# A change to a kernel

A Trainium2 kernel in Tile. Each change is traced through the code before it is run; then its result is given, and at the end why.

## The inputs

From the reference program:

~~~python
D_MODEL = 1024
BATCH = 1
SEQ = 256
DEPTH = 2
CTX_LEN = 256
GRID_W = 64
EPS = 1e-6
MLSTM_HEADS = 4
MLSTM_HEAD_DIM = D_MODEL // 8
MLSTM_WIDTH = MLSTM_HEADS * MLSTM_HEAD_DIM
MLSTM_CHUNK = 128
FORGET_BIAS = 4.0
SGU_GROUPS = 4
SGU_WIDTH = D_MODEL // 4
SGU_CHUNK = 128
CONV_WIDTH = D_MODEL // 4
CONV_K = 31
MIX_WIDTH = MLSTM_WIDTH + SGU_WIDTH + CONV_WIDTH
FFN_HIDDEN = int(math.ceil(8 * D_MODEL / 3 / 256)) * 256
Q_OFF = 0
K_OFF = MLSTM_WIDTH
V_OFF = 2 * MLSTM_WIDTH
O_OFF = 3 * MLSTM_WIDTH
GATE_OFF = 4 * MLSTM_WIDTH
SGU_OFF = GATE_OFF + 4 * MLSTM_HEADS
CONV_OFF = SGU_OFF + 2 * SGU_WIDTH
IN_COLS = CONV_OFF + 2 * CONV_WIDTH
HEAD_DIM = 64
N_HEADS = D_MODEL // HEAD_DIM
HEADS_A = N_HEADS // 2
HEADS_B = N_HEADS - HEADS_A
GQA_GROUP = 4
KV_A = HEADS_A // GQA_GROUP
KV_B = HEADS_B // GQA_GROUP
WINDOW = 128
Q_BLOCK = 128
HEADS_C = D_MODEL // (2 * HEAD_DIM)
FFN_HIDDEN_2 = ((8 * D_MODEL // 3 + 255) // 256) * 256
ROPE_THETA = 10000.0
NEG_INF = -1e30
def setup_inputs(seed=0):
    out = dict(first_inputs(seed))
    for name, value in second_inputs(seed + 1).items():
        if name != "x":
            out[name + "_2"] = value
    return out
def setup_inputs(seed=0):
    import zlib
    import numpy as np
    out = dict(_drawn_inputs(seed))
    spreads = {}
    factors = {'norm1_g': 5.265,
     'mlstm_g': 8.0,
     'sgu_ln_g': 8.0,
     'sgu_ln_b': 8.0,
     'sgu_b': 8.0,
     'conv_b': 8.0,
     'conv_ln_g': 8.0,
     'conv_ln_b': 8.0,
     'norm2_g': 6.511,
     'final_g': 2.76,
     'norm_mix_w_2': 8.0,
     'norm_ffn_w_2': 6.717,
     'ev_qn_a_2': 8.0,
     'ev_kn_a_2': 8.0,
     'ev_qn_b_2': 8.0,
     'ev_kn_b_2': 8.0,
     'ev_sink_a_2': 8.0,
     'od_qn_2': 8.0,
     'od_kn_2': 8.0,
     'od_lq1_2': 64.0,
     'od_lk1_2': 64.0,
     'od_lq2_2': 4.819,
     'od_lk2_2': 53.261,
     'od_subln_2': 64.0}
    for name, (base, spread) in spreads.items():
        noise = np.random.default_rng([zlib.crc32(name.encode()), seed]).standard_normal(out[name].shape)
        drawn = base * np.exp(spread * noise) if base else spread * noise
        out[name] = __import__('jax').numpy.asarray(drawn.astype(out[name].dtype))
    for name, factor in factors.items():
        out[name] = (out[name] * factor).astype(out[name].dtype)
    return out
~~~

## The kernel

This version passes the check below. Parts that the changes do not touch are left out, as marked.

~~~python
import math
from contextlib import ExitStack
import numpy as np
import concourse.bass as bass
import concourse.tile as tile
from concourse import mybir
F32 = mybir.dt.float32
F32R = mybir.dt.float32r
I32 = mybir.dt.int32
AF = mybir.ActivationFunctionType
ALU = mybir.AluOpType
AX = mybir.AxisListType
PSUM = bass.MemoryType.PSUM
D = 1024
KT = 8
T = 512
EPS = 1e-6
HID = 2816
HT = 22
HALF = 11
NEG = -1e30
CTX = (0, 256)
LAT = (256, 512)
ALL = (0, 512)
PV = {}
# ... lines 26 to 30 left out
NPV = _off
RV = {"bv": (0, 512), "bs": (512, 256), "slg": (768, 256), "slb": (1024, 256)}
NRV = 1280
# ... lines 34 to 36 left out
CS = {"ident": (0, 128), "mf": (128, 128), "mb": (256, 128)}
NCS = 384
CG = {"sel": (0, 512), "reset": (512, 512)}
NCG = 1024
GN = {(0, 0, 1): 0, (0, 1, 1): 1, (0, 0, 2): 2, (0, 1, 2): 3, "final": 4,
      (1, 0, 1): 5, (1, 1, 1): 6, (1, 0, 2): 7, (1, 1, 2): 8}
IN1 = ["gates", "k0", "k1", "k2", "k3", "q0", "q1", "q2", "q3", "V0", "V1", "a0", "g0", "a1", "g1", "u0", "u1", "S0",
       "o0", "o1", "o2", "o3"]
LOW = 300
LOWC = 600
HSB = 3
LOWN = 300
SMM = 0
STOP = 2
TAIL = 2
HEAD = 2
PTACT = True
MANUAL = False
LATE = 4
RATE = {"ev": 0.6, "evo": 1.5, "od": 1.8}
RS = 2
START = (5, 6)
PE_C = [1, 3, 4]
PACE = {"m1": 1.5, "o": 0.5, "f00": 5.0, "d00": 4.0, "f01": 1.5, "d01": 1.0, "f10": 1.0, "d10": 1.0}
DO = lambda names: [("do", t) for t in names.split()]
PLAN = [DO("a0 g0") + [("low", LOWC, "conv", 0)] + DO("a1 g1") + [("low", LOWC, "conv", 1)] + DO("S0") + [("low", LOWN, "sgu_norm")]
        + DO("k2 k3 q0 q1 q2 q3 V0 V1") + [("low", LOW, "mods")]
        + [("step", 0, 0, True, True, True)] + DO("u0") + [("step", 1, 1, True, True, True)] + DO("u1")
        + [("low", LOWN, "sgu_mix", 0), ("low", LOWN, "sgu_mix", 1), ("low", LOWN, "conv_norm"), ("step", 1, 0, False, True, True)]
        + DO("o0") + [("step", 0, 1, False, True, True)] + DO("o1") + [("step", 2, 0, False, True, True)]
        + DO("o2 o3") + [("post", 1), ("post", 0), ("step", 3, 1, False, True, True), ("split",)]
        + [("step", 3, 0, False, False, True), ("step", 2, 1, False, False, True), ("post", 3), ("post", 2), ("out",)],
        DO("k2 k3 q0 q1 q2 q3 V0 V1") + [("step", 0, 0, True, True, False)] + DO("a0") + [("step", 1, 1, True, True, False)] + DO("g0")
        + [("step", 1, 0, False, True, False)] + DO("a1") + [("step", 0, 1, False, True, False)] + DO("g1") + [("conv", 0)] + DO("o0 o1")
        + [("step", 2, 0, False, True, True)] + DO("o2 o3") + [("conv", 1), ("step", 3, 1, False, True, True)] + DO("u0 u1")
        + [("step", 3, 0, False, False, True)] + DO("S0") + [("step", 2, 1, False, False, True), ("conv_norm",), ("sgu_norm",),
        ("sgu_mix", 0), ("sgu_mix", 1), ("post", 3), ("post", 2)]]
EV = ["k", "v", "qa0", "qa1", "qb0", "qb1"]
OD = ["k0", "q0", "k1", "q1", "k2", "q2", "k3", "q3", "v0", "v1", "v2", "v3"]
class Net:
    def __init__(self, ctx, tc, i, o, dbg=None):
        self.tc, self.nc, self.i, self.o, self.dbg = tc, tc.nc, i, o, dbg or {}
        nc = self.nc
        self.glob = ctx.enter_context(tc.tile_pool(name="glob", bufs=1))
        self.wp = ctx.enter_context(tc.tile_pool(name="wp", bufs=3))
        self.mp = ctx.enter_context(tc.tile_pool(name="mp", bufs=2))
        self.np_ = ctx.enter_context(tc.tile_pool(name="np", bufs=2))
        self.ps = ctx.enter_context(tc.tile_pool(name="ps", bufs=3, space=PSUM))
# ... lines 85 to 90 left out
        self.cols = g.tile([128, 4 * KT], F32, name="cols")
        nc.sync.dma_start(out=self.cols, in_=i["ccol"])
        nc.scalar.activation(out=self.cols, in_=self.cols, func=AF.Silu)
        self.cst = g.tile([128, NCS], F32, name="cst")
        nc.sync.dma_start(out=self.cst, in_=i["cst"])
        self.ident = self.C("ident")
        self.gn = g.tile([128, 9, KT], F32, name="gn")
        nc.sync.dma_start(out=self.gn, in_=i["gn"])
        self.mb_t = g.tile([128, 4, 48], F32, name="modb")
        nc.sync.dma_start(out=self.mb_t, in_=i["modb"])
        self.cv = [None, None]
        self.xT = [g.tile([128, T], F32, name=f"xT{k}") for k in range(KT)]
        self.ones = g.tile([128, 128], F32, name="ones")
        nc.vector.memset(self.ones, 1.0)
        self.aH = [g.tile([128, T], F32R, name=f"aH{k}") for k in range(KT)]
        self.aL = [g.tile([128, T], F32R, name=f"aL{k}") for k in range(KT)]
    def C(self, name):
        o, w = CS[name]
        return self.cst[:, o:o + w]
    def cvec(self, b, s):
        nc = self.nc
        t = self.cv[s] = self.mp.tile([128, D], F32, tag="cv", name=f"cv{b}{s}")
        nc.sync.dma_start(out=t, in_=self.i["cvec"][2 * b + s:2 * b + s + 1, :].to_broadcast([128, D]))
        nc.scalar.activation(out=t, in_=t, func=AF.Silu)
    def cvecs(self, b):
        for s in range(2):
            self.cvec(b, s)
    def mod_new(self, b, l):
        self.mod[b, l] = self.glob.tile([128, 2, 48], F32, name=f"mod{b}{l}")
        for w in (1, 2):
            self.modA[b, l, w] = self.glob.tile([128, 2, KT], F32, name=f"modA{b}{l}{w}")
    def mod_gain(self, b, l, c, s):
        wh = 1 if c == 1 else 2
        self.nc.vector.scalar_tensor_tensor(out=self.modA[b, l, wh][:, s, :], in0=self.mvec(b, l, c, s), scalar=1.0,
                                            in1=self.gn[:, GN[b, l, wh], :], op0=ALU.add, op1=ALU.mult)
    def mod_tile(self, b, l, j, streams, w=None):
        nc = self.nc
        m = self.mod[b, l]
        if w is None:
            w = self.mp.tile([128, D], F32, tag="mw", bufs=2, name=f"mw{b}{l}{j}")
        nc.sync.dma_start(out=w, in_=self.i["modw"][b, l, j])
        for s in streams:
            junk = self.mp.tile([128, D], mybir.dt.bfloat16, tag="junk", bufs=1, name="junk")
# ... lines 134 to 139 left out
    def mods_pe(self, c, room, pr, pm, between=None):
        nc = self.nc
        for k in range(KT):
            if between is not None:
                between(k)
            w = room()
            nc.sync.dma_start(out=w, in_=self.i["modn"][PE_C.index(c), k])
            for h in range(2):
                nc.tensor.matmul(out=pr[32 * h:32 * h + 2, :], lhsT=self.cols[:, 2 * k:2 * k + 2], rhs=w[:, 512 * h:512 * h + 512],
                                 start=k == 0, stop=k == KT - 1)
        row = room()
        for h in range(2):
            nc.scalar.copy(out=row[0:2, 512 * h:512 * h + 512], in_=pr[32 * h:32 * h + 2, :])
        for j in range(KT):
            nc.tensor.transpose(out=pm[:, 2 * j:2 * j + 2], in_=row[0:2, 128 * j:128 * j + 128], identity=self.ident[0:2, 0:2])
        m = self.mod[0, 0][:, :, 8 * c:8 * c + 8]
        nc.vector.tensor_tensor(out=m, in0=pm[:, 0:16].rearrange("p (j s) -> p s j", s=2),
                                in1=self.mb_t[:, 0, 8 * c:8 * c + 8].unsqueeze(1).to_broadcast([128, 2, KT]), op=ALU.add)
        if c in (1, 4):
            wh = 1 if c == 1 else 2
            gn = self.gn[:, GN[0, 0, wh], :].unsqueeze(1).to_broadcast([128, 2, KT])
            nc.vector.scalar_tensor_tensor(out=self.modA[0, 0, wh], in0=m, scalar=1.0, in1=gn, op0=ALU.add, op1=ALU.mult)
    def start(self):
        nc = self.nc
        with ExitStack() as ctx:
            mf = ctx.enter_context(self.tc.tile_pool(name="mf", bufs=4))
            pp = ctx.enter_context(self.tc.tile_pool(name="nps", bufs=1, space=PSUM))
            pc, pb, pr, pm = [pp.tile([128, T], F32, name=n) for n in ("npc", "npb", "pr", "pm")]
            self.cvec(0, 1)
            self.cvec(0, 0)
            acc = None
            for k in range(KT):
                nc.sync.dma_start(out=self.xT[k], in_=self.i["xT"][:, k, :])
                sq = mf.tile([128, T], F32, tag="sq", name="sq")
                nc.scalar.activation(out=sq, in_=self.xT[k], func=AF.Square)
                if acc is None:
                    acc = sq
                elif k < KT - 1:
                    a2 = mf.tile([128, T], F32, tag="sqa", name="sqa")
                    nc.vector.tensor_tensor(out=a2, in0=acc, in1=sq, op=ALU.add)
                    acc = a2
            def between(k):
                if k == RS:
                    self.rstd_rows([acc, sq], T, 1.0 / D, pc, pb)
                self.mod_tile(0, 0, k, (1, 0), mf.tile([128, D], F32, tag="mw", name=f"mw00{k}"))
                if k in START:
                    self.pre.append(self.weights(self.i["win1"][0][len(self.pre)]))
            self.mods_pe(1, lambda: mf.tile([128, D], F32, tag="mn", name="mn"), pr, pm, between)
            for s, cols in ((1, CTX), (0, LAT)):
                for k in range(KT):
                    self.apply(self.xT, k, cols, self.modA[0, 0, 1][:, s, k:k + 1], self.mod[0, 0][:, s, k:k + 1], pb[:, cols[0]:cols[1]])
    def mod_queue(self, b, l, tiles, streams):
        for j in tiles:
            self.bg.append((len(streams), lambda j=j: self.mod_tile(b, l, j, streams), (b, l, j // 8)))
    def work(self, n):
        self.credit = min(self.credit + n, 2.0 * n + 4.0)
        while self.bg and self.credit >= self.bg[0][0]:
            c, fn, _ = self.bg.pop(0)
            self.credit -= c
            if self.fence is None or c == 0:
                fn()
            else:
                with self.tc.issue_after(self.fence):
                    fn()
    def need(self, key):
        while any(x[2] == key for x in self.bg):
            self.credit = self.bg[0][0]
            self.work(0.0)
    def mvec(self, b, l, c, s):
        return self.mod[b, l][:, s, 8 * c:8 * c + 8]
    def rsq(self, x, n, scale, alone=False):
        nc = self.nc
        t_ = lambda nm: self.np_.tile([128, 8], F32, tag=nm, name=nm)[:, :n]
# ... lines 213 to 215 left out
        if alone and self.long is not None:
            self.tc.add_manual_dep(r.ins, self.long.name, mybir.DependencyInfo(mybir.DependencyClass.NoSync, mybir.DependencyReason.DATA),
# ... lines 218 to 225 left out
    def rstd_rows(self, sqs, n, scale, pc, pb):
        nc = self.nc
        nt = n // 128
        for t in range(nt):
            for i, sq in enumerate(sqs):
                nc.tensor.matmul(out=pc[:, t:t + 1], lhsT=sq[:, 128 * t:128 * t + 128], rhs=self.ones[:, 0:1],
                                 start=i == 0, stop=i == len(sqs) - 1)
        y = self.rsq(pc[:, :nt], nt, scale, True)
        dg = self.np_.tile([128, T], F32, tag="dg", bufs=1, name="dg")
        for t in range(nt):
            nc.vector.tensor_scalar(out=dg[:, 128 * t:128 * t + 128], in0=self.ident, scalar1=y[:, t:t + 1], scalar2=None, op0=ALU.mult)
        nc.tensor.matmul(out=pb[:, :n], lhsT=self.ones, rhs=dg[:, :n], start=True, stop=True)
    def rstd(self, src, cols, pc, pb):
# ... lines 239 to 242 left out
        for k in range(KT):
            sq = self.np_.tile([128, 256], F32, tag="sq", bufs=3, name="sq")
# ... lines 245 to 249 left out
            else:
                a2 = self.np_.tile([128, 256], F32, tag="sqa", name="sqa")
# ... lines 252 to 254 left out
    def norm(self, src, cols, A, B, room=None):
        nc = self.nc
        c0, c1 = cols
        n = c1 - c0
        with ExitStack() as ctx:
            if room is None:
                pp = ctx.enter_context(self.tc.tile_pool(name="nps", bufs=1, space=PSUM))
                room = lambda nm: pp.tile([128, T], F32, name=nm)
            pc, pb = room("npc"), room("npb")
            self.rstd(src, cols, pc, pb)
            for k in range(KT):
                self.apply(src, k, cols, A[:, k:k + 1], B[:, k:k + 1], pb[:, :n])
    def apply(self, src, k, cols, a, b, pb):
        nc = self.nc
        c0, c1 = cols
        t = self.np_.tile([128, 256], F32, tag="xn", name="xn")[:, :c1 - c0]
        hi, lo = self.aH[k][:, c0:c1], self.aL[k][:, c0:c1]
        nc.vector.scalar_tensor_tensor(out=t, in0=src[k][:, c0:c1], scalar=a, in1=pb, op0=ALU.mult, op1=ALU.mult)
        nc.scalar.activation(out=hi, in_=t, func=AF.Identity, bias=b, scale=1.0)
        self.fence = nc.vector.scalar_tensor_tensor(out=lo, in0=t, scalar=b, in1=hi, op0=ALU.add, op1=ALU.subtract).ins
    def split_plain(self, x, hi, lo):
        self.nc.scalar.copy(out=hi, in_=x)
        self.fence = self.nc.vector.tensor_tensor(out=lo, in0=x, in1=hi, op=ALU.subtract).ins
    def weights(self, src, n=1024):
        nc = self.nc
        pool, tg = self.wsrc[self.wcount % len(self.wsrc)]
        self.wcount += 1
        kw = {} if not tg else {"bufs": 1}
        raw = pool.tile([128, 1024], F32, tag="raw" + tg, name="raw", **kw)
        nc.sync.dma_start(out=raw[:, :n], in_=src)
        hi = pool.tile([128, 1024], F32R, tag="hi" + tg, name="whi", **kw)
        nc.scalar.copy(out=hi[:, :n], in_=raw[:, :n])
        lo = pool.tile([128, 1024], F32R, tag="lo" + tg, name="wlo", **kw)
        nc.vector.tensor_tensor(out=lo[:, :n], in0=raw[:, :n], in1=hi[:, :n], op=ALU.subtract)
        return hi, lo
    def more_weights(self, pool, n):
        self.wsrc = [(self.wp, "")] * 3 + [(pool, f"x{j}") for j in range(n)]
        self.wcount = 0
    def less_weights(self):
        self.wsrc = [(self.wp, "")]
    def mm3(self, out, wh, wl, xh, xl, start, stop):
        mm = self.nc.tensor.matmul
        mm(out=out, lhsT=wh, rhs=xh, start=start, stop=False)
        mm(out=out, lhsT=wh, rhs=xl, start=False, stop=False)
        mm(out=out, lhsT=wl, rhs=xh, start=False, stop=stop)
    def accA(self, outs, ws, xs, cols, first=True, last=True):
        c0, c1 = cols
        H, L = xs
        n = len(H)
        for k in range(n):
            q = slice(128 * k, 128 * k + 128)
            for out, w in zip(outs, ws):
                self.mm3(out, w[0][:, q], w[1][:, q], H[k][:, c0:c1], L[k][:, c0:c1], first and k == 0, last and k == n - 1)
    def accB(self, out, ws, t):
        for k in range(KT):
            w, q = ws[k // 4], slice(256 * (k % 4), 256 * (k % 4) + 256)
            xh, xl = self.aH[k][:, 128 * t:128 * t + 128], self.aL[k][:, 128 * t:128 * t + 128]
            self.mm3(out, xh, xl, w[0][:, q], w[1][:, q], k == 0, k == KT - 1)
    def mm_tile(self, name="mm"):
        return self.ps.tile([128, T], F32, tag="mm", name=name)
    @staticmethod
    def order(n, colsets, head, tail):
        if len(colsets) == 1:
            return [(j, colsets[0]) for j in range(n)]
        out = [(j, c) for c in colsets for j in range(head)]
        out += [(j, ALL) for j in range(head, n - tail)]
        out += [(j, c) for c in colsets for j in range(n - tail, n)]
        return out
    def residual(self, j, ps, cols, gains):
        nc = self.nc
        c0, c1 = cols
        for s, (a, b) in ((1, CTX), (0, LAT)):
            a, b = max(a, c0), min(b, c1)
            if a < b:
                r = nc.vector.scalar_tensor_tensor(out=self.xT[j][:, a:b], in0=ps[:, a - c0:b - c0],
                                                   scalar=gains[s][:, j:j + 1], in1=self.xT[j][:, a:b],
                                                   op0=ALU.mult, op1=ALU.add)
                self.fence = r.ins
    def out_proj(self, src, colsets, gains, pace, after=None):
        ws = {}
        gains = self.gains(gains)
        for j, cols in self.order(KT, colsets, 0, TAIL):
            if j not in ws:
                ws[j] = self.weights(src[j])
            n = cols[1] - cols[0]
            p = self.mm_tile("po")
            self.accA([p[:, :n]], [ws[j]], (self.aH, self.aL), cols)
            self.residual(j, p, cols, gains)
            if after is not None and j == KT - 1 and cols == CTX:
                after()
            self.work(pace)
    def ffn(self, gu, dn, colsets, gains, phase, after=None):
# ... lines 347 to 349 left out
        with self.tc.tile_pool(name="ffn", bufs=1) as fp:
# ... lines 351 to 354 left out
            for hf in range(2):
                tg = "" if both else str(hf) + "_"
                hH = [fp.tile([128, w_h], F32R, tag=f"hH{tg}{i}", name=f"hH{i}") for i in range(HALF)]
                hL = [fp.tile([128, w_h], F32R, tag=f"hL{tg}{i}", name=f"hL{i}") for i in range(HALF)]
                hs.append((hH, hL))
                ws = {}
                for i, cols in self.order(HALF, colsets, HEAD if hf == 0 else 0, 0):
# ... lines 362 to 372 left out
                    sg = fp.tile([128, T], F32, tag="sg", bufs=2, name="sg")
                    nc.scalar.activation(out=sg[:, :n], in_=pg[:, :n], func=AF.Silu)
                    h = fp.tile([128, T], F32, tag="hf", bufs=2, name="hf")
# ... lines 376 to 385 left out
    def down(self, dns, colsets, gains, hs, pace, skew, after=None):
# ... lines 387 to 390 left out
        for j, cols in (self.order(KT, colsets, 0, TAIL if skew else 0) if both else [(j, LAT) for j in range(KT)]):
            c0, c1 = cols if both else (0, 256)
            p = self.mm_tile("pd")
            for n, (q, a, b) in enumerate(todo):
                if (j, n) not in ws:
                    ws[j, n] = self.weights(dns[q][j][:, 128 * a:128 * b], 128 * (b - a))
                H, L = hs[q]
# ... lines 398 to 403 left out
    def mixer1(self, l, pace):
        nc, tc = self.nc, self.tc
        last = l == 1
        with ExitStack() as ctx:
            mx = ctx.enter_context(tc.tile_pool(name="mx", bufs=1))
            pp = ctx.enter_context(tc.tile_pool(name="pp", bufs=1, space=PSUM))
            pv = mx.tile([128, NPV], F32, name="pv")
            nc.sync.dma_start(out=pv, in_=self.i["pv1"][l])
            sel = mx.tile([128, 512], F32, name="sel")
            nc.sync.dma_start(out=sel, in_=self.i["cstg"][:, 0:512])
            rv = mx.tile([128, NRV], F32, name="rv")
            nc.sync.dma_start(out=rv, in_=self.i["rv1"][l:l + 1, :].to_broadcast([128, NRV]))
            sgb = mx.tile([128, 2, 128], F32, name="sgb")
            nc.sync.dma_start(out=sgb, in_=self.i["sgub"][l])
            sws = mx.tile([128, 4, 128], F32, name="sws")
            nc.sync.dma_start(out=sws, in_=self.i["sguw"][l])
            def V(name, j=0):
                return pv[:, PV[name][0] + j:PV[name][0] + j + 1]
            def R(name):
                return rv[:, RV[name][0]:RV[name][0] + RV[name][1]]
            def temp(name):
                return mx.tile([128, T], F32, tag="tmp", bufs=2, name=name)
            qT = mx.tile([128, 4, T], F32, name="qT")
            kT = mx.tile([128, 4, T], F32, name="kT")
            va = mx.tile([128, 4, 4, 129], F32, name="va")
            nc.vector.memset(va[:, :, :, 128:129], 1.0)
            so = [mx.tile([128, T], F32, name=f"so{h}") for h in range(4)]
            uT = [mx.tile([128, T], F32, name=f"uT{h}") for h in range(2)]
            vs = mx.tile([128, 4, 256], F32, name="vs")
            cv = [mx.tile([128, T], F32, name=f"cv{h}") for h in range(2)]
            pc = [mx.tile([128, 286], F32, name=f"pc{h}") for h in range(2)]
            px0 = mx.tile([128, 4, 94], F32, name="px0")
            px1 = mx.tile([128, 640], F32, name="px1")
# ... lines 437 to 444 left out
            RT = mx.tile([128, T], F32, name="RT")
            MW = mx.tile([128, T], F32, name="MW")
            cols = mx.tile([128, 4, 100], F32, name="cols")
            en = mx.tile([128, 4, 36], F32, name="en")
# ... lines 449 to 452 left out
            def interior(j):
                lat = px0[:, :, 15:79] if j == 0 else px1[:, 192:448].rearrange("p (r w) -> p r w", r=4)
                return pc[j][:, 15:271], lat
            def rows4(ap):
                return ap.rearrange("p (r w) -> p r w", r=4)
# ... lines 458 to 509 left out
            with tc.tile_pool(name="gp", bufs=1) as gp:
                G = gp.tile([36, T], F32, name="G")
                FG = gp.tile([36, T], F32, name="FG")
                reset = gp.tile([36, T], F32, name="reset")
# ... lines 514 to 522 left out
                tmp = gp.tile([36, T], F32, name="g_t")
# ... lines 524 to 529 left out
                bc = gp.tile([36, T], F32, name="bc")
# ... lines 531 to 535 left out
                d0 = gp.tile([36, T], F32, name="d0")
# ... lines 537 to 540 left out
                M = MW[0:36, :]
# ... lines 542 to 547 left out
                mi = gp.tile([36, 4], F32, name="mi")
# ... lines 549 to 555 left out
                for c in range(4):
                    p = self.ps.tile([128, T], F32, tag="aux", bufs=1, name="ptr")
# ... lines 558 to 560 left out
            tp = ctx.enter_context(tc.tile_pool(name="tp", bufs=1))
            Cst = [tp.tile([128, 4, 129], F32, name=f"Cst{d_}") for d_ in range(2)]
            hs, sts = {}, {}
            def tokens(c):
                return slice(128 * c, 128 * c + 128)
            def big(name, bufs=2):
                return tp.tile([128, 4, 128], F32, tag=name, bufs=bufs, name=name)
            def step(c, d_, first, update, output):
# ... lines 569 to 571 left out
                def spread(r):
                    pb = pp.tile([128, 4, 128], F32, tag="bc", name="pb")
                    for h in range(4):
                        nc.tensor.matmul(out=pb[:, h, :], lhsT=sel[r:r + 4, 128 * h:128 * h + 128], rhs=MW[r:r + 4, tokens(c)],
                                         start=True, stop=True)
                    return pb
                pb = spread(row)
                E = big("E")
# ... lines 580 to 584 left out
                if not first:
# ... lines 586 to 588 left out
                    dec = tp.tile([128, 4], F32, tag="dec", bufs=2, name="dec")
                    nc.vector.tensor_copy(out=dec, in_=wb[:, :, tl])
                if update:
                    p = self.ps.tile([128, T], F32, tag="aux", bufs=1, name="pkn")
# ... lines 593 to 597 left out
                if output:
                    if c not in sts:
                        sts.clear()
                        st = pp.tile([128, 4, 128], F32, tag="st", name="st")
                        for h in range(4):
                            nc.tensor.matmul(out=st[:, h, :], lhsT=kT[:, h, tokens(c)], rhs=qT[:, h, tokens(c)],
                                             start=True, stop=True)
                        sts[c] = st
                    nc.vector.tensor_tensor(out=E, in0=sts[c], in1=E, op=ALU.mult)
                    if not first:
                        nc.vector.tensor_tensor(out=wb, in0=qT[:, :, tokens(c)], in1=wb, op=ALU.mult)
                    nm = pp.tile([128, 4, 256], F32, tag="nu", name="nm")
                    for h in range(4):
                        nc.tensor.matmul(out=nm[:, h, 0:129], lhsT=E[:, h, :], rhs=va[:, c, h, :], start=True, stop=first)
                        if not first:
                            nc.tensor.matmul(out=nm[:, h, 0:129], lhsT=wb[:, h, :], rhs=Cst[d_][:, h, :], start=False, stop=True)
                    den = tp.tile([128, 4], F32, tag="den", bufs=2, name="den")
                    nc.scalar.activation(out=den, in_=nm[:, :, 128], func=AF.Abs)
# ... lines 616 to 625 left out
                if update:
                    U = pp.tile([128, 4, 256], F32, tag="nu", name="U")
                    for h in range(4):
                        nc.tensor.matmul(out=U[:, h, 0:129], lhsT=ks[:, h, :], rhs=va[:, c, h, :], start=True, stop=True)
                    if first:
                        nc.vector.tensor_copy(out=Cst[d_], in_=U[:, :, 0:129])
# ... lines 632 to 635 left out
            def post(c):
# ... lines 637 to 639 left out
                ss = tp.tile([128, 4], F32, tag="pss", bufs=2, name="pss")
# ... lines 641 to 643 left out
                p = self.ps.tile([128, T], F32, tag="aux", bufs=1, name="pht")
# ... lines 645 to 650 left out
            def taps(ct, out, src_, ks_):
                for n_, k_ in enumerate(ks_):
                    w = V("cw", ct * 31 + k_)
                    if n_ == 0:
                        nc.vector.tensor_scalar(out=out, in0=src_(k_), scalar1=w, scalar2=V("cb", ct), op0=ALU.mult, op1=ALU.add)
                    else:
                        stt(out=out, in0=src_(k_), scalar=w, in1=out, op0=ALU.mult, op1=ALU.add)
            def conv(ct):
                if not last:
                    taps(ct, cv[ct][:, 0:256], lambda k_: pc[ct][:, k_:k_ + 256], range(31))
                if ct == 0:
                    taps(0, rows4(cv[0][:, 256:512]), lambda k_: px0[:, :, k_:k_ + 64], range(31))
                else:
                    taps(1, cv[1][:, 256:512], lambda k_: px1[:, 64 * (k_ - 12):64 * (k_ - 12) + 256], range(12, 19))
            def conv_norm():
                p = self.ps.tile([128, T], F32, tag="aux", bufs=1, name="pcm")
# ... lines 667 to 674 left out
                pc_ = self.ps.tile([128, T], F32, tag="aux", bufs=1, name="pcv")
                pb_ = pp.tile([128, T], F32, tag="bc", name="pcb")
# ... lines 677 to 680 left out
            def sgu_norm():
# ... lines 682 to 684 left out
                mv = tp.tile([128, 4, 2], F32, name="mv")
                for t in toks:
                    st6 = tp.tile([128, 6], F32, tag="st6", bufs=2, name="st6")
# ... lines 688 to 696 left out
            def sgu_mix(ct):
                p = self.ps.tile([128, T], F32, tag="aux", bufs=1, name="psg")
                for t in toks:
                    for e in range(2):
                        g = 2 * ct + e
                        nc.tensor.matmul(out=p[64 * e:64 * e + 64, 128 * t - c0:128 * t - c0 + 128],
                                         lhsT=vs[:, t, 64 * g:64 * g + 64], rhs=sws[:, g, :], start=True, stop=True)
                nt = n_x // 128
                y = temp("ysg")
# ... lines 706 to 708 left out
                nc.vector.tensor_tensor(out=uT[ct][:, c0:c1], in0=uT[ct][:, c0:c1], in1=y[:, :n_x], op=ALU.mult)
            def low(n, *item):
                with tc.high_priority(offset=-n):
                    f[item[0]](*item[1:])
            def mods():
                for c in (3, 4):
                    pr = self.mm_tile("pr")
                    self.mods_pe(c, lambda: self.mp.tile([128, D], F32, tag="mw", bufs=2, name="mn"), pr, pr)
            ys = so + uT + cv
            def split(cs):
                for k, y in enumerate(ys):
                    self.split_plain(y[:, cs[0]:cs[1]], self.aH[k][:, cs[0]:cs[1]], self.aL[k][:, cs[0]:cs[1]])
            def out():
                self.out_proj(self.i["wout"][0], [CTX], (0, 0, 1), PACE["o"])
                self.layer_norm(0, 0, 2, CTX, lambda nm: pp.tile([128, T], F32, tag="bc" if nm == "npc" else "st", name=nm))
            f = {"low": low, "mods": mods, "do": do, "step": step, "post": post, "conv": conv, "conv_norm": conv_norm,
                 "split": lambda: split(CTX), "out": out, "sgu_norm": sgu_norm, "sgu_mix": sgu_mix}
            for p_ in PLAN[l]:
                f[p_[0]](*p_[1:])
            split(LAT)
    def rows2(self, mx):
        rows = mx.tile([128, NR2], F32, name="rows")
        self.nc.sync.dma_start(out=rows, in_=self.i["rv2"].to_broadcast([128, NR2]))
        self.rot = mx.tile([128, 256], F32, name="rot")
        self.nc.sync.dma_start(out=self.rot, in_=self.i["rot"])
        return rows
    def tables(self, mx, rows, names, tag, scale=1.0):
        nc = self.nc
        n = len(names)
        C = mx.tile([128, 2, n, 64], F32, name=f"tC{tag}")
        S = mx.tile([128, 2, n, 64], F32, name=f"tS{tag}")
        W = mx.tile([128, n, 64], F32, name=f"tW{tag}")
# ... lines 741 to 750 left out
        if n == 1:
            C, S, W = C.to_broadcast([128, 2, 4, 64]), S.to_broadcast([128, 2, 4, 64]), W.to_broadcast([128, 4, 64])
        return C, S, W.unsqueeze(1).to_broadcast([128, 2, 4, 64])
    def ahead(self, srcs):
        nxt = None
        for src in srcs:
            w, nxt = nxt, self.weights(src)
            if w is not None:
                yield w
        yield nxt
# ... lines 761 to 775 left out
    def fill_late(self, n):
        fs, self.late = self.late[:n], self.late[n:]
        for f in fs:
            for _ in f():
                yield 0.43
    def stream(self, *parts):
        for part in parts:
            n, had = 0, len(self.late)
            for c in part:
                yield c
                n += 1
                if n == LATE and had:
                    yield from self.fill_late(had)
            if had and n < LATE:
                yield from self.fill_late(had)
    def weave(self, main, fill, rate):
        debt = 0.0
        for c in main:
            debt += c * rate
            while debt > 0.0:
                d = next(fill, None)
                if d is None:
                    break
                debt -= d
    def drain(self, fill):
        for _ in fill:
            pass
    @staticmethod
    def pipe(units):
        seq = []
        for u in list(units) + [None] * 4:
            seq.append(u)
            for st, lag in ((0, 0), (1, 2), (2, 3), (3, 4)):
                if len(seq) > lag and seq[-1 - lag] is not None:
                    f, cost = seq[-1 - lag][st]
                    if f is not None:
                        f()
                        yield cost
    def qk(self, mx, pp, p, tab, rotate, kind, dst):
        nc = self.nc
        C, S, W = tab
        sq = mx.tile([128, 8, 64], F32, tag="q_sq", bufs=1, name="q_sq")
        nc.scalar.activation(out=sq, in_=p.rearrange("p (g d) -> p g d", d=64), func=AF.Square)
        ss = mx.tile([128, 8], F32, tag="q_ss", bufs=2, name="q_ss")
        nc.vector.tensor_reduce(out=ss, in_=sq, axis=AX.X, op=ALU.add)
        y = self.rsq(ss, 8, 1.0 / 64.0)
        t1 = mx.tile([128, 8, 64], F32, tag="q_t1", bufs=2, name="q_t1")
# ... lines 823 to 832 left out
        if kind == "q":
            st = mx.tile([128, 8, 2, 64], F32R, tag="q_st", bufs=2, name="q_st")
            nc.scalar.copy(out=st[:, :, 0, :], in_=t1)
            nc.vector.tensor_tensor(out=st[:, :, 1, :], in0=t1, in1=st[:, :, 0, :], op=ALU.subtract)
            def late():
                for t in range(2):
                    self.turned(pp, [st[:, 4 * t + h, :, :] for h in range(4)], dst[:, :, 128 * t:128 * t + 128])
                    yield
            return late
        sts = []
        for t in range(2):
            st = mx.tile([128, 4, 4, 64], F32R, tag="q_st", bufs=2, name="k_st")
# ... lines 845 to 848 left out
        def late():
            for t in range(2):
                for e in range(2):
                    self.turned(pp, [sts[t][:, h, 2 * e:2 * e + 2, :] for h in range(4)], dst[e][:, :, 128 * t:128 * t + 128])
                    yield
        return late
    def turn_tile(self, pp, name):
        self.tcount = 1 - self.tcount
        if self.tcount:
            return pp.tile([128, 4, 128], F32, tag="pt", name=name)
        return self.ps.tile([128, T], F32, tag="aux", bufs=1, name=name).rearrange("p (h d) -> p h d", h=4)
    def turned(self, pp, srcs, dst):
        nc = self.nc
        pt = self.turn_tile(pp, "ptq")
        for h, a in enumerate(srcs):
            nc.tensor.transpose(out=pt[:, h, :], in_=a.bitcast(F32).rearrange("p e d -> p (e d)"), identity=self.ident)
        nc.scalar.copy(out=dst, in_=pt)
    def scores(self, pp, q, ks, n):
        self.scount += 1
        S = self.mm_tile("S") if SMM and self.scount % SMM == 0 else pp.tile([128, T], F32, tag="S", bufs=2, name="S")
        nc = self.nc
        nc.tensor.matmul(out=S[:, :n], lhsT=q, rhs=ks[0][:, :n], start=True, stop=False)
        nc.tensor.matmul(out=S[:, :n], lhsT=q, rhs=ks[1][:, :n], start=False, stop=True)
        return S
    def transposed(self, mx, pp, P, nk, on_act):
        nc = self.nc
        pt = self.turn_tile(pp, "ptp")
        for kc in range(nk):
            nc.tensor.transpose(out=pt[:, kc, :], in_=P[:, 128 * kc:128 * kc + 128], identity=self.ident)
        PT = mx.tile([128, 4, 128], F32, tag="P", bufs=5, name="PT")
        (nc.scalar.copy if on_act else nc.vector.tensor_copy)(out=PT[:, :nk, :], in_=pt[:, :nk, :])
        return PT
    def even(self):
        nc, tc = self.nc, self.tc
        with ExitStack() as ctx:
            mx = ctx.enter_context(tc.tile_pool(name="mx", bufs=1))
            pp = ctx.enter_context(tc.tile_pool(name="pp", bufs=1, space=PSUM))
# ... lines 886 to 890 left out
            nsink = mx.tile([128, 8], F32, name="nsink")
            nc.vector.tensor_scalar(out=nsink, in0=sink, scalar1=-1.0, scalar2=None, op0=ALU.mult)
            ks = [mx.tile([128, 4, T], F32R, name=f"ks{e}") for e in range(2)]
            vN = mx.tile([128, 4, 256], F32, name="vN")
            y32 = [mx.tile([128, T], F32, name=f"y32_{k}") for k in range(KT)]
# ... lines 896 to 899 left out
            def chunk(nme, toks):
                if nme[0] == "q" and nme not in qs:
                    qs[nme] = mx.tile([128, 4, T], F32R, tag="qs", bufs=2, name="qs")
                def done(pr, p):
                    sl = slice(256 * pr, 256 * pr + 256)
                    if nme == "v":
                        nc.scalar.copy(out=vN[:, 2 * pr:2 * pr + 2, :], in_=p.rearrange("p (t d) -> p t d", t=2))
                    elif nme == "k":
                        return self.qk(mx, pp, p, tabs["k"], pr == 1, "k", [k_[:, :, sl] for k_ in ks])
                    else:
                        return self.qk(mx, pp, p, tabs[nme[:2]], pr == 1, "q", qs[nme][:, :, sl])
                return self.chunk(ws, toks, done)
            mf, mb = self.C("mf"), self.C("mb")
            def units(g, t):
                nk = 2 if t < 2 else 4
                n = 128 * nk
                G = {}
                def unit(e):
                    h = 4 * g + e
                    U = {}
                    def first():
                        if e == 0:
                            G["sm"] = mx.tile([128, 4], F32, tag="sm", bufs=3, name="sm")
                            G["nm"] = mx.tile([128, 4], F32, tag="nmx", bufs=3, name="nmx")
                        S = self.scores(pp, qs[EV[2 + g]][:, e, 128 * t:128 * t + 128], [k_[:, g, :] for k_ in ks], n)
# ... lines 925 to 931 left out
                        U["P"] = mx.tile([128, T], F32, tag="P", bufs=5, name="P")
                        nc.scalar.activation(out=U["P"][:, :n], in_=S[:, :n], func=AF.Exp, bias=m1, scale=1.0,
                                             accum_out=G["sm"][:, e:e + 1])
                    def second():
                        U["PT"] = self.transposed(mx, pp, U["P"], nk, PTACT or e % 2)
                    def third():
                        if e == 0:
                            G["po"] = pp.tile([128, 4, 64], F32, tag="po", name="pov")
# ... lines 940 to 946 left out
                        if g < 2:
                            es = mx.tile([128, 4], F32, tag="es", bufs=2, name="es")
# ... lines 949 to 952 left out
                        G["oN"] = mx.tile([128, 4, 64], F32, tag="oN", bufs=2, name="oN")
                        nc.vector.tensor_tensor(out=G["oN"], in0=po, in1=sm.unsqueeze(2).to_broadcast([128, 4, 64]), op=ALU.mult)
                    def fourth():
                        pt = self.turn_tile(pp, "pto")
                        for a in range(2):
                            nc.tensor.transpose(out=pt[:, a, :], in_=G["oN"][:, 2 * a:2 * a + 2, :].rearrange("p h d -> p (h d)"),
                                                identity=self.ident)
                            nc.scalar.copy(out=y32[2 * g + a][:, 128 * t:128 * t + 128], in_=pt[:, a, :])
                    return (first, 0.11 * nk), (second, 0.06 * nk), (third, 0.21 * nk), (fourth if e == 3 else None, 0.15)
                return [unit(e) for e in range(4)]
            def split(cols):
                c0, c1 = cols
                for k in range(KT):
                    self.split_plain(y32[k][:, c0:c1], self.aH[k][:, c0:c1], self.aL[k][:, c0:c1])
            with ExitStack() as man:
# ... lines 968 to 974 left out
                self.drain(self.pipe(units(3, 0) + units(3, 1)))
                split(CTX)
                fill = self.out_stream(ws, range(KT), CTX, (1, 0, 1))
                self.weave(self.pipe(units(3, 2) + units(3, 3)), fill, RATE["evo"])
                split(LAT)
                self.drain(fill)
                self.layer_norm(1, 0, 2, CTX, lambda nm: pp.tile([128, T], F32, tag="S", bufs=2, name=nm))
                self.drain(self.out_stream(ws, range(KT), LAT, (1, 0, 1)))
    def out_stream(self, ws, js, cols, gains):
        n = cols[1] - cols[0]
        gains = self.gains(gains)
        for j in js:
            p = self.mm_tile("po")
            w = next(ws)
            for k in range(KT):
                q = slice(128 * k, 128 * k + 128)
                self.mm3(p[:, :n], w[0][:, q], w[1][:, q], self.aH[k][:, cols[0]:cols[1]], self.aL[k][:, cols[0]:cols[1]], k == 0, k == KT - 1)
                if k % 2:
                    yield 0.64
            self.residual(j, p, cols, gains)
    def odd(self):
        nc, tc = self.nc, self.tc
        lam_init = 0.8 - 0.6 * math.exp(-0.3 * 1)
        with ExitStack() as ctx:
            mx = ctx.enter_context(tc.tile_pool(name="mx", bufs=1))
            pp = ctx.enter_context(tc.tile_pool(name="pp", bufs=1, space=PSUM))
            rows = self.rows2(mx)
            tabs = {"k": self.tables(mx, rows, ("ok",), "k"), "q": self.tables(mx, rows, ("oq",), "q", 0.125)}
            lam = mx.tile([128, 2], F32, name="lam")
            lj = mx.tile([128, 64], F32, name="lj")
            for a in range(2):
                o1, o2 = R2[f"l{2 * a + 1}"][0], R2[f"l{2 * a + 2}"][0]
                nc.vector.tensor_tensor_reduce(out=lj, in0=rows[:, o1:o1 + 64], in1=rows[:, o2:o2 + 64], scale=1.0, scalar=0.0,
                                               op0=ALU.mult, op1=ALU.add, accum_out=lam[:, a:a + 1])
            nc.scalar.activation(out=lam, in_=lam, func=AF.Exp)
            nlam = mx.tile([128, 1], F32, name="nlam")
            nc.vector.tensor_tensor(out=nlam, in0=lam[:, 1:2], in1=lam[:, 0:1], op=ALU.subtract)
            nc.vector.tensor_scalar(out=nlam, in0=nlam, scalar1=-lam_init, scalar2=None, op0=ALU.add)
            sub = mx.tile([128, 128], F32, name="sub")
            o, w_ = R2["sub"]
            nc.vector.tensor_scalar(out=sub, in0=rows[:, o:o + w_], scalar1=1.0 - lam_init, scalar2=None, op0=ALU.mult)
            y32 = [mx.tile([128, 256], F32, name=f"y32_{k}") for k in range(KT)]
            lim = float(np.finfo(np.float32).max) / 4096.0
            K = {}
            ws = self.ahead([self.i["win3"][2 * OD.index(f"{n}{j}") + e] for j in range(4) for n in "kqv" for e in range(2)]
                            + [self.i["wout"][3][j] for j in range(KT)])
            def chunk(nme, j):
                sl = lambda pr: slice(256 * pr, 256 * pr + 256)
                if nme == "k":
                    ks = K["k", j] = [mx.tile([128, 4, T], F32R, tag=f"ks{e}", bufs=2 if e == 0 else 1, name=f"ks{e}") for e in range(2)]
                    return self.chunk(ws, (0, 1, 2, 3), lambda pr, p: self.qk(mx, pp, p, tabs["k"], pr == 1, "k", [k_[:, :, sl(pr)] for k_ in ks]))
                if nme == "q":
                    q = K["q", j] = mx.tile([128, 4, 256], F32R, tag="qs", bufs=1, name="qs")
                    return self.chunk(ws, (2, 3), lambda pr, p: self.qk(mx, pp, p, tabs["q"], True, "q", q))
                vN = K["v", j] = mx.tile([128, 4, 256], F32, tag="vN", bufs=2, name="vN")
                def done(pr, p):
                    nc.scalar.copy(out=vN[:, 2 * pr:2 * pr + 2, :], in_=p.rearrange("p (t d) -> p t d", t=2))
                return self.chunk(ws, (0, 1, 2, 3), done)
            def units(j, t):
                G = {}
                def unit(e):
                    U = {"P": []}
                    def first(a):
                        if a == 0:
                            U["sm"] = mx.tile([128, 2], F32, tag="sm", bufs=4, name="sm")
                            U["nm"] = mx.tile([128, 2], F32, tag="nmx", bufs=4, name="nmx")
                        S = self.scores(pp, K["q", j][:, 2 * e + a, 128 * t:128 * t + 128], [k_[:, 2 * e + a, :] for k_ in K["k", j]], T)
                        m1 = U["nm"][:, a:a + 1]
                        nc.vector.tensor_reduce(out=m1, in_=S, axis=AX.X, op=ALU.max, negate=True)
                        P = mx.tile([128, T], F32, tag="P", bufs=5, name="P")
                        nc.scalar.activation(out=P, in_=S, func=AF.Exp, bias=m1, scale=1.0, accum_out=U["sm"][:, a:a + 1])
                        U["P"].append(P)
                        if a == 0:
# ... lines 1048 to 1053 left out
                    def second():
                        U["PT"] = self.transposed(mx, pp, U["P"][0], 4, True)
                    def third():
                        if e == 0:
                            G["po"] = pp.tile([128, 2, 128], F32, tag="po", name="pov")
# ... lines 1059 to 1064 left out
                        ab = mx.tile([128, 2, 128], F32, tag="ab", bufs=1, name="ab")
# ... lines 1066 to 1068 left out
                        ss = mx.tile([128, 2], F32, tag="o_ss", bufs=2, name="o_ss")
                        nc.vector.tensor_reduce(out=ss, in_=ab, axis=AX.X, op=ALU.add)
                        ok = mx.tile([128, 2], F32, tag="o_ok", bufs=2, name="o_ok")
# ... lines 1072 to 1075 left out
                        oN = G["oN"] = mx.tile([128, 2, 128], F32, tag="oN", bufs=2, name="oN")
                        nc.vector.tensor_tensor(out=oN, in0=po, in1=ok.unsqueeze(2).to_broadcast([128, 2, 128]), op=ALU.mult)
                        nc.vector.tensor_tensor(out=oN, in0=oN, in1=sub.unsqueeze(1).to_broadcast([128, 2, 128]), op=ALU.mult)
                    def fourth():
                        pt = self.turn_tile(pp, "pto")
                        for a in range(2):
                            nc.tensor.transpose(out=pt[:, a, :], in_=G["oN"][:, a, :], identity=self.ident)
                            nc.scalar.copy(out=y32[2 * j + a][:, 128 * t:128 * t + 128], in_=pt[:, a, :])
# ... lines 1084 to 1101 left out
    def layer_norm(self, b, l, which, cols, room=None):
        sh = 0 if which == 1 else 3
        self.need((b, l, sh + 1))
        s = 1 if cols == CTX else 0
        self.norm(self.xT, cols, self.modA[b, l, which][:, s, :], self.mvec(b, l, sh, s), room)
    def gains(self, key):
        b, l, which = key
        c = 2 if which == 1 else 5
        self.need((b, l, c))
        return [self.mvec(b, l, c, s) for s in range(2)]
    def dumpx(self, name):
        if name in self.dbg:
            for k in range(KT):
                self.nc.sync.dma_start(out=self.dbg[name][:, k, :], in_=self.xT[k])
    def dumpa(self, name):
        if name in self.dbg:
            for k in range(KT):
                for a in range(0, T, 256):
                    t = self.np_.tile([128, 256], F32, tag="xn", name="dbg")
                    self.nc.vector.tensor_tensor(out=t, in0=self.aH[k][:, a:a + 256], in1=self.aL[k][:, a:a + 256], op=ALU.add)
                    self.nc.sync.dma_start(out=self.dbg[name][:, k, a:a + 256], in_=t)
    def run(self, stop=None):
        nc, i = self.nc, self.i
        both = [CTX, LAT]
        for b in range(2):
            for l in range(2):
                self.mod_new(b, l)
        self.start()
        self.mod_queue(0, 0, range(16, 24), (0, 1))
        self.mixer1(0, PACE["m1"])
        self.mod_queue(0, 0, range(40, 48), (0, 1))
        self.mod_queue(0, 1, range(0, 16), (0, 1))
        self.mod_queue(0, 1, range(16, 48), (0,))
        self.bg.append((0, lambda: self.cvecs(1), None))
        self.mod_queue(1, 0, range(48), (0, 1))
        self.mod_queue(1, 1, range(0, 16), (0, 1))
        self.mod_queue(1, 1, range(16, 48), (0,))
        self.out_proj(i["wout"][0], [LAT], (0, 0, 1), PACE["o"])
        self.layer_norm(0, 0, 2, LAT)
        self.ffn(i["wgu"][0], i["wdn"][0], both, (0, 0, 2), "00", lambda: self.layer_norm(0, 1, 1, CTX))
        self.dumpx("x00")
        if stop == "x00":
# ... lines 1144 to 1151 left out
        self.layer_norm(0, 1, 2, LAT)
        self.ffn(i["wgu"][1], i["wdn"][1], [LAT], (0, 1, 2), "01", lambda: self.layer_norm(1, 0, 1, CTX))
        self.dumpx("x01")
        if stop == "x01":
            return
        with self.tc.tile_pool(name="nps", bufs=1, space=PSUM) as pp:
            pc = pp.tile([128, T], F32, name="npc")
            pb = pp.tile([128, T], F32, name="npb")
# ... lines 1160 to 1168 left out
        self.layer_norm(1, 0, 2, LAT)
        self.ffn(i["wgu"][2], i["wdn"][2], both, (1, 0, 2), "10", lambda: self.layer_norm(1, 1, 1, CTX))
        self.dumpx("x10")
        if stop == "x10":
# ... lines 1173 to 1179 left out
def lay(inp):
# ... lines 1181 to 1214 left out
    cl = np.tile(np.arange(64, dtype=np.float32), rows)
# ... lines 1216 to 1223 left out
    Q, K, V, O, GT, SG, CV = 0, 512, 1024, 1536, 2048, 2064, 2576
# ... lines 1225 to 1232 left out
        def tile_(t):
            if t == "gates":
                return gates
            o = base[t[0]] + 128 * int(t[1])
            return w[:, o:o + 128]
# ... lines 1238 to 1280 left out
def build(tc, i, o, dbg=None, stop=None):
    with ExitStack() as ctx:
        Net(ctx, tc, i, o, dbg).run(stop)
def kernel(**inputs):
    import concourse.bacc as bacc
    from concourse.bass_utils import run_bass_kernel_spmd
    nc = bacc.Bacc("TRN2", target_bir_lowering=False, num_devices=1)
    arrays, i = {}, {}
    for name, a in lay(inputs).items():
        arrays["in_" + name] = a
        i[name] = nc.dram_tensor("in_" + name, a.shape, mybir.dt.from_np(a.dtype), kind="ExternalInput").ap()
    o = {"out": nc.dram_tensor("out_0", (128, KT, 256), F32, kind="ExternalOutput").ap()}
# ... lines 1293 to 1298 left out
~~~

## The check

Each version is built for the chip and then run in the instruction-level simulator with its race detector on. The run must end, and the outputs must be finite and agree with the reference within bounds. A version can fail by a data race, a semaphore race, a deadlock, NaN or inf, wrong values, a read of memory that it has not written, or a refusal by the build. The simulator fills memory that was never written with NaN and refuses most reads of bytes that still belong to an earlier tile. Tile gives a tile its slot at its first write; tiles of one tag take their slots in the order in which the code first writes them, while other ready work may be reordered; a deadlock over slots is found when the kernel is built.

## Change 1, to the kernel above

~~~diff
--- before.py
+++ after.py
@@ -44,6 +44,7 @@
        "o0", "o1", "o2", "o3"]
 LOW = 300
 LOWC = 600
+MPE = (4,)
 HSB = 3
 LOWN = 300
 SMM = 0
@@ -57,14 +58,15 @@
 RS = 2
 START = (5, 6)
 PE_C = [1, 3, 4]
-PACE = {"m1": 1.5, "o": 0.5, "f00": 5.0, "d00": 4.0, "f01": 1.5, "d01": 1.0, "f10": 1.0, "d10": 1.0}
+PACE = {"m1": 0.0, "o": 0.5, "f00": 5.0, "d00": 4.0, "f01": 1.5, "d01": 1.0, "f10": 1.0, "d10": 1.0}
 DO = lambda names: [("do", t) for t in names.split()]
-PLAN = [DO("a0 g0") + [("low", LOWC, "conv", 0)] + DO("a1 g1") + [("low", LOWC, "conv", 1)] + DO("S0") + [("low", LOWN, "sgu_norm")]
-        + DO("k2 k3 q0 q1 q2 q3 V0 V1") + [("low", LOW, "mods")]
-        + [("step", 0, 0, True, True, True)] + DO("u0") + [("step", 1, 1, True, True, True)] + DO("u1")
-        + [("low", LOWN, "sgu_mix", 0), ("low", LOWN, "sgu_mix", 1), ("low", LOWN, "conv_norm"), ("step", 1, 0, False, True, True)]
-        + DO("o0") + [("step", 0, 1, False, True, True)] + DO("o1") + [("step", 2, 0, False, True, True)]
-        + DO("o2 o3") + [("post", 1), ("post", 0), ("step", 3, 1, False, True, True), ("split",)]
+W1 = 4.0
+PLAN = [DO("a0 g0") + [("low", LOWC, "conv", 0)] + DO("a1 g1") + [("low", LOWC, "conv", 1)] + DO("S0")
+        + DO("k2 k3 q0 q1 q2 q3 V0 V1")
+        + [("step", 0, 0, True, True, True)] + DO("u0") + [("step", 1, 1, True, True, True), ("sgu_norm",), ("work", W1)] + DO("u1")
+        + [("step", 1, 0, False, True, True), ("work", W1)] + DO("o0") + [("step", 0, 1, False, True, True), ("conv_norm",), ("work", W1)] + DO("o1")
+        + [("step", 2, 0, False, True, True), ("sgu_mix", 0), ("sgu_mix", 1), ("work", W1)]
+        + DO("o2 o3") + [("low", LOW, "mods"), ("post", 1), ("post", 0), ("work", W1), ("step", 3, 1, False, True, True), ("split",), ("work", W1)]
         + [("step", 3, 0, False, False, True), ("step", 2, 1, False, False, True), ("post", 3), ("post", 2), ("out",)],
         DO("k2 k3 q0 q1 q2 q3 V0 V1") + [("step", 0, 0, True, True, False)] + DO("a0") + [("step", 1, 1, True, True, False)] + DO("g0")
         + [("step", 1, 0, False, True, False)] + DO("a1") + [("step", 0, 1, False, True, False)] + DO("g1") + [("conv", 0)] + DO("o0 o1")
@@ -711,7 +713,7 @@
                 with tc.high_priority(offset=-n):
                     f[item[0]](*item[1:])
             def mods():
-                for c in (3, 4):
+                for c in MPE:
                     pr = self.mm_tile("pr")
                     self.mods_pe(c, lambda: self.mp.tile([128, D], F32, tag="mw", bufs=2, name="mn"), pr, pr)
             ys = so + uT + cv
@@ -722,7 +724,7 @@
                 self.out_proj(self.i["wout"][0], [CTX], (0, 0, 1), PACE["o"])
                 self.layer_norm(0, 0, 2, CTX, lambda nm: pp.tile([128, T], F32, tag="bc" if nm == "npc" else "st", name=nm))
             f = {"low": low, "mods": mods, "do": do, "step": step, "post": post, "conv": conv, "conv_norm": conv_norm,
-                 "split": lambda: split(CTX), "out": out, "sgu_norm": sgu_norm, "sgu_mix": sgu_mix}
+                 "work": self.work, "split": lambda: split(CTX), "out": out, "sgu_norm": sgu_norm, "sgu_mix": sgu_mix}
             for p_ in PLAN[l]:
                 f[p_[0]](*p_[1:])
             split(LAT)
@@ -1127,7 +1129,7 @@
             for l in range(2):
                 self.mod_new(b, l)
         self.start()
-        self.mod_queue(0, 0, range(16, 24), (0, 1))
+        self.mod_queue(0, 0, range(16, 32), (0, 1))
         self.mixer1(0, PACE["m1"])
         self.mod_queue(0, 0, range(40, 48), (0, 1))
         self.mod_queue(0, 1, range(0, 16), (0, 1))
~~~

### Trace

1. The hunks in order.
 - `MPE = (4,)` is a new constant.
 - `PACE["m1"]` goes from 1.5 to 0.0.
 - `W1 = 4.0` is new. The layer-0 `PLAN` is reordered: `sgu_norm`, `conv_norm` and `sgu_mix` lose their `low` wrapper and move, `mods` moves after `o2 o3`, and six `("work", W1)` entries appear. Tags touched include "aux", "bc", "tmp", "mw" and "mm".
 - `mods` loops over `MPE` instead of `(3, 4)`, so it writes only columns 32..39 of `mod[0,0]`, plus `modA[0,0,2]`.
 - `f` gains `"work": self.work`.
 - The queue before `mixer1` becomes `range(16, 32)`, covering columns 16..31 of `mod[0,0]`.

2. Names and indices. `MPE` is a module constant that `mods` reads at call time. `PE_C.index(4)` is 2, so `modn` row 2 is loaded, the row that c = 4 used before. `self.work` takes one number, and `f[p_[0]](*p_[1:])` passes 4.0. In `mods_pe`, c = 4 takes the `if c in (1, 4)` branch and writes `modA[0,0,2]` for both streams from `m`. The names resolve and the shapes are unchanged.

3. Does the moved `sgu_norm`, `conv_norm` or `sgu_mix` read anything too early? `S0`, which by its name fills the SGU input, comes before `sgu_norm`. The two `conv` calls come before `conv_norm`. `u0` and `u1` come before `sgu_mix`, which multiplies `uT[ct]`, and `sgu_norm` precedes it as well. `split` reads `so + uT + cv` after all of them. The interiors of `do`, `sgu_norm` and `conv_norm` are partly left out, but the printed order puts every producer before its reader.

4. Do the moved blocks disturb slots? Each "aux" use in `sgu_mix` and `post` is allocated, filled and evacuated inside one function, and `conv_norm` allocates "aux" twice in succession, with its middle lines left out. Its "bc" tile is allocated between two steps, where `spread` has a fresh "bc" per call. `mods` holds one "mm" tile of three and rotates "mw" over two slots, with `mod_tile` taking the same "mw" tag. First writes within a tag follow code order, so the low offset does not let later `mod_tile` writes overtake `mods` in that tag. The printed lines show no cycle.

5. Who now writes columns 24..31 of `mod[0,0]`, the c = 3 shift? Before the change, `mods` called `mods_pe(3, ...)` inside the plan, ahead of `("out",)`. Now only the queued entries j = 24..31 write them, through `mod_queue`, with key `(b, l, j // 8)` = (0,0,3). Entries j = 16..23 carry (0,0,2). There are 16 entries, each costing `len(streams)` = 2, 32 credits in all.

6. Who reads them first? `out()` ends with `self.layer_norm(0, 0, 2, CTX, ...)`. There `sh = 3`, the call is `self.need((b, l, sh + 1))`, that is (0,0,4), and then `self.mvec(b, l, sh, s)` hands columns 24..31 of stream 1 to `norm` as `B`. `apply` reads `B[:, k:k + 1]` as `bias=b` on ScalarE and `scalar=b` on VectorE.

7. Does `need` force those entries out? Its loop is `while any(x[2] == key for x in self.bg)`. At that point no entry has key (0,0,4): c = 4 is produced by `mods`, and the j = 40.. entries are queued only after `mixer1` returns, with keys (0,0,5) and later layers. The condition is false on the first test, and nothing is drained. Elsewhere the convention works because c = 4 queued after c = 3 drags c = 3 along; here that link is gone. The remaining protection is the credit count.

8. Credits by hand, from 0 at entry (the initial value sits in left-out `__init__` lines). `work(n)` sets `self.credit = min(self.credit + n, 2.0 * n + 4.0)`.
 - Any call paced by `m1` adds 0.0; its cap is 4.0, so a credit of 0 stays 0.
 - First `work(4.0)`, after `sgu_norm`: min(4, 12) = 4, so j = 16 and 17 run, leaving 0.
 - Second, after step (1,0): j = 18, 19. Third, after `conv_norm`: j = 20, 21.
 - Fourth, after `sgu_mix`: j = 22, 23. Fifth, after the posts: j = 24, 25.
 - Sixth, after `split`: j = 26, 27. That is 12 entries for 24 credits.
 The steps and posts that follow contain no printed `work` call.

9. Then `out_proj(..., [CTX], (0, 0, 1), PACE["o"])`. `gains` calls `need((0,0,2))`; j = 16..23 are done, so it drains nothing. `order` with one column set gives eight trips, each ending in `self.work(0.5)`, cap 5.0. Credits run 0.5, 1.0, 1.5, 2.0: trip 4 runs j = 28 and drops to 0. Trips 5 to 8 repeat this and run j = 29. Total executed: 14. Entries j = 30 and 31 are still in `bg`.

10. At `layer_norm(0,0,2,CTX)` the first trip, k = 0, reads column 24, written by j = 24. A middle trip, k = 5, reads column 29, written on the last `out_proj` trip. Trip k = 6 reads column 30 of stream 1, and k = 7 reads column 31. No instruction emitted earlier writes these two. `mod_new` only allocates `mod00` in the one-buffer "glob" pool; `start` writes c = 0 (through `mod_tile(0, 0, k, ...)`, j = 0..7) and c = 1; `mods` writes 32..39.

11. Could the scheduler bring j = 30 and 31 ahead of the read? They are emitted later, in the LAT `out_proj` after `mixer1`, where another eight half-credits run exactly two entries. A write traced after a read of the same bytes is a WAR dependency, which keeps it behind the read. So the two bias columns hold never-written memory on every schedule. The counter-case is a hidden `work` call or initial credit supplying four more credits before `out()`; the printed lines show none.

12. Consequence. If the read were let through, `aH[6][:, 0:256]` and `aH[7][:, 0:256]` would take the fill value NaN, which would spread into the first FFN's context columns. The read of unwritten bytes comes before any bad output, so NaN in a result would be its later face.

13. Weighing. The names, the plan order and the slots close. The fault that stands is the dropped c = 3 producer, with `need((0,0,4))` no longer standing for c = 3 and the credits short by two entries. It does not depend on timing. The forecast is a read of never-written `mod00` columns 30 and 31 in the context layer norm, with NaN as the rival label.

Verdict before the run: it reads memory that it has not written, or goes out of bounds (chance of passing: 10 in 100).

### Result

The version read memory that it had not written, or went out of bounds.

~~~text
RuntimeError: Attempt to read data for sbuf tensor mod00_105 (id: 35) accessed memory that's uninitialized
~~~

## Trying a fix

Steps 7 and 10 found it: mod00_105 is the mod00 tile whose shift columns 30 and 31 the context layer_norm reads; the message names no column. The repair drains key (0,0,3) before that read; layer_norm covers every caller, whatever the credits.

~~~diff
--- before.py
+++ after.py
@@ -1104,4 +1104,5 @@
     def layer_norm(self, b, l, which, cols, room=None):
         sh = 0 if which == 1 else 3
+        self.need((b, l, sh))
         self.need((b, l, sh + 1))
         s = 1 if cols == CTX else 0
~~~

The new need runs entries 30 and 31 before norm is traced, so all eight shift columns have a writer; each takes 2 credits, within the cap of 4.0 in work(0.0). Other callers already drain the shift with the later gain, so their order should hold. The two extra mod_tile calls use the rotating mw tag and the one-slot junk tag and no PSUM in printed lines. A race or wrong value hidden by the early stop remains possible, but looks unlikely. Chance of passing: 88 in 100.

The patched version passed the check.

The run confirms that draining (0,0,3) clears the unwritten read; the patched version was not run on a chip. It cures the fault and gives up only the pacing of the last two entries through the latent `out_proj`. "Other callers already drain the shift with the later gain" is false for `layer_norm(0, 0, 2, LAT)`: (0,0,4) is never queued there either. A further `("work", W1)` before `("out",)` would also pay.

## Why change 1 failed

The deciding rule comes from the code: `need` drains the queue only while some entry has the key asked for. Before the change, `for c in (3, 4)` in `mods` wrote both chunks inside the plan, ahead of `("out",)`, so the shift did not depend on the key or on credits. A chip would be harmed too (not run): both writes are traced after the reads, so the norm would take whatever bytes lay there as its shift.

The trace in hindsight. The forecast was right. Step 7 decided it, with the credit count of steps 8 and 9. Step 8 took a starting credit of 0 from left-out `__init__` lines, and step 11 left open a hidden `work` call or initial credit worth four more; the result and the pass of the patched version, which differs only in draining the shift key, together settle that no such supply covered every entry. Steps 3 and 4 rest partly on left-out bodies, and the first run stopped at the unwritten read, so it does not fully test their order claims, though the build, where a deadlock over slots is found, went through; the patched version, which keeps those moves, passed the check.

To carry over. When a producer moves from inline code to a queue drained by key, check that every entry is emitted before the first read: because the reader asks for that key, because it asks for a key that is really queued behind it, or because the paced credits, counted, suffice.
